# A change to a kernel

A Trainium2 kernel in raw Bass. Each change is traced through the code before it is run; then its result is given, and at the end why.

## The inputs

From the reference program:

~~~python
D_MODEL = 1024
BATCH = 1
SEQ = 256
DEPTH = 2
GRID_W = 64
CTX_LEN = 256
HEAD_DIM = 64
MIX_WIDTH = D_MODEL
RET_WIDTH = MIX_WIDTH // 4
SSD_WIDTH = MIX_WIDTH // 2
NA_WIDTH = MIX_WIDTH - RET_WIDTH - SSD_WIDTH
RET_HEADS = RET_WIDTH // HEAD_DIM
RET_DK = HEAD_DIM
SSD_HEADS = SSD_WIDTH // HEAD_DIM
SSD_HEADDIM = HEAD_DIM
SSD_GROUPS = 2
SSD_STATE = 64
SSD_CONV = 3
NA_HEADS = NA_WIDTH // HEAD_DIM
NA_WIN_ROWS = 8
NA_WIN_COLS = 16
NA_QBLOCK_COLS = 16
NA_KEY_COLS = NA_QBLOCK_COLS + NA_WIN_COLS
SCAN_CHUNK = 128
N_EXPERTS = 16
N_GROUPS = 4
EXPERTS_PER_GROUP = N_EXPERTS // N_GROUPS
TOP_K = 2
D_EXPERT = D_MODEL // 2
ROPE_BASE = 10000.0
EPS = 1e-6
IN_COLS = 4 * RET_WIDTH + 2 * SSD_WIDTH + 2 * SSD_GROUPS * SSD_STATE + 2 * SSD_HEADS + 3 * NA_WIDTH
SSD_XBC = SSD_WIDTH + 2 * SSD_GROUPS * SSD_STATE
SSD_XB = SSD_WIDTH + SSD_GROUPS * SSD_STATE
kernel_name = "hybrid_prefix_retention_ssd_natten_moe"
~~~

The reference program's inputs, by name, type and shape:

~~~text
x: float32 [1, 256, 1024]
c: float32 [1, 1024]
ctx: float32 [1, 256, 1024]
c_ctx: float32 [1024]
w_mod: float32 [2, 1024, 6144]
b_mod: float32 [2, 6144]
norm_mix: float32 [2, 1024]
norm_ffn: float32 [2, 1024]
w_in: float32 [2, 1024, 3088]
w_out: float32 [2, 1024, 1024]
ret_decay_f: float32 [2, 4]
ret_decay_b: float32 [2, 4]
ssd_conv_w: float32 [2, 3, 768]
ssd_conv_b: float32 [2, 768]
ssd_dt_bias_f: float32 [2, 8]
ssd_dt_bias_b: float32 [2, 8]
ssd_a_log_f: float32 [2, 8]
ssd_a_log_b: float32 [2, 8]
ssd_d: float32 [2, 8]
ssd_norm: float32 [2, 512]
na_q_norm: float32 [2, 64]
na_k_norm: float32 [2, 64]
na_rpb: float32 [2, 4, 15, 31]
router_w: float32 [1024, 16]
router_b: float32 [16]
w_gate: float32 [2, 16, 1024, 512]
w_up: float32 [2, 16, 1024, 512]
w_down: float32 [2, 16, 512, 1024]
~~~

## The kernel

This version passes the check below. Parts that the changes do not touch are left out, as marked.

~~~python
from contextlib import ExitStack
from dataclasses import dataclass
import math
import numpy as np
import concourse.bass as bass
from concourse import mybir
F32 = mybir.dt.float32
U32 = mybir.dt.uint32
I32 = mybir.dt.int32
ALU = mybir.AluOpType
ACT = mybir.ActivationFunctionType
AX = mybir.AxisListType
P = 128
D = 1024
KD = D // P
DEPTH = 2
GRID = 64
CTX = 256
SEQ = 256
TOK = CTX + SEQ
NT = TOK // P
HD = 64
RET_H, SSD_H, NA_H = 4, 8, 4
# ... lines 24 to 27 left out
EPS = 1e-6
# ... lines 29 to 38 left out
N_OUT = 2
SLOT = 4096
C_ID, C_LE, C_GT, C_GE, C_LT, C_ONE, C_DRET = (P * i for i in range(7))
# ... lines 42 to 52 left out
def shape_constants():
# ... lines 54 to 64 left out
    for n in range(2):
        t = np.arange(P) + n * P
        for axis, pos in enumerate((t // GRID, t % GRID)):
# ... lines 68 to 78 left out
def trunk(nc, ins, out):
    x, ctx_in = ins["x"], ins["ctx"]
    es = ExitStack()
    with es:
        sems = {}
        def S(name):
            if name not in sems:
                sems[name] = es.enter_context(nc.semaphore(name))
            return sems[name]
        def per_layer(name, l):
            T = len(tiles(l))
            jobs = in_jobs(l)
# ... lines 91 to 97 stand in the diff
                "vw_dve": 6, "st_pe": 6, "h_dve": 6, "mix_tr": KD, "mixT": KD,
                "diag0": len(segs(l)), "row0": len(segs(l)), "diag1": len(segs(l)), "row1": len(segs(l)),
                "ld_rowp": 16, "ld_bias": 16, "ld_nvw": 16, "nv_pe": NT, "nv_act": NT // 2,
            }
            table.update(dict.fromkeys(("sc_pe", "sl_dve", "mret_dve", "v_pool", "y_pe", "comb_dve", "dx_pool", "yz_dve",
                                        "yss_act", "gn_ms", "gn_rs", "na_out"), T))
            table.update(dict.fromkeys(("mf_dve", "mb_pool", "diag_pe"), 2 * T))
            table.update(dict.fromkeys(("s_pe", "mx_dve", "p_act", "pt_pe", "pt_dve", "pv_pe"), NA_H * T))
            table.update({"turn_pe": KD, "turn_act": KD, "f_stored": 16, "chosen_dve": 1, "pos_pe": 1, "rounds_dve": 1, "order_dve": 1})
# ... lines 107 to 113 stand in the diff
        def sb(name, *shape):
            return es.enter_context(nc.sbuf_tensor(name, [P, *shape], F32))
        h = sb("h", NT, D)
        featT = sb("featT", KD, TOK)
        tokA = sb("tokA", NT, D)
        ring = sb("ring", 2, SLOT)
        const = sb("const", N_CONST)
        colp = sb("colp", DEPTH, N_COLP)
        condT = sb("condT", KD, 2)
        silT = sb("silT", KD, 32)
        mod = sb("mod", DEPTH, 48, 2)
        modA = sb("modA", DEPTH, 2, KD, 2)
        rw = sb("rw", KD + 1, NE)
        rb = sb("rb", NE)
        stat = sb("stat", 24)
        stat2 = sb("stat2", 24)
# ... lines 130 to 132 left out
        rounds = es.enter_context(nc.sbuf_tensor("rounds", [P, 2 * DEPTH], I32))
# ... lines 134 to 170 left out
        xpad = carve(6, 2, CTX + 2)
# ... lines 172 to 187 left out
        diag = carve(2, D)
        grow = carve(2, D)
# ... lines 190 to 195 left out
        bias = carve(NA_H, 6, GRID)
# ... lines 197 to 255 left out
        ps = es.enter_context(nc.psum_tensor("ps", [P, 8, 512], F32))
        ident = const[:, C_ID:C_ID + P]
# ... lines 258 to 287 left out
        def tiles(l):
            return list(range(NT)) if l < DEPTH - 1 else [2, 3]
# ... lines 290 to 301 left out
        def cols_needed(l, piece, t):
            full = l < DEPTH - 1 or t >= 2
# ... lines 304 to 311 left out
        def segs(l):
            return [0, 1] if l < DEPTH - 1 else [1]
        def dve_jobs_done(l, name, i):
            jobs = in_jobs(l)
            n = next(n for n, q in enumerate(jobs) if q[0] == name and q[2] == i and q[3] == "D")
# ... lines 317 to 319 left out
        for l in range(DEPTH):
            STREAMS.append([(l, n) for n in range(N_FIRST, N_MOD)]
                           + [(l + 1, n) for n in range(N_FIRST) if l + 1 < DEPTH])
# ... lines 323 to 330 left out
        def mod_copy(l, u):
            if l > 0 and u < mods_in_scan(l):
                return tokA[:, u % 4, 768:768 + mod_width(l)]
            at = 512 * (u % 4)
            return featT.rearrange("p k c -> p (k c)")[:, at:at + mod_width(l)]
# ... lines 336 to 350 left out
        def static_pieces():
            p = []
            for l in range(DEPTH):
                if l == 0:
                    p += [("mod", *q) for q in STREAMS[0]]
                p += [("in", l, n) for n in range(N_IN)]
                p += [("mod", *q) for q in STREAMS[l + 1]]
                p += [("out", l, n) for n in range(N_OUT)]
# ... lines 359 to 362 left out
        def stream_of(piece):
            return next(n for n, q in enumerate(STREAMS) if piece[1:] in q)
# ... lines 365 to 367 left out
        def use_of(piece):
            kind, l, n = piece
            if kind == "mod":
                st = stream_of(piece)
                return "mod_pe", st, (STREAMS[st].index((l, n)) + 1) * 512 // mod_width(st)
            if kind == "in":
                return "in_pe", l, 1 + max(i for i, j in enumerate(in_jobs(l)) if j[0] == IN_PIECES[n][0])
            return "out_pe", l, N_OUT * (len(tiles(l)) - 1) + n + 1
        def before(piece):
            ps_ = static_pieces()
            same = [q for q in ps_[:ps_.index(piece)] if slot_of(q) == slot_of(piece)]
# ... lines 379 to 384 stand in the diff
            T = len(tiles(l))
            return (first * (2 * NT // 4) + n_round * (2 * T // 4) + (q // 4 + 1)) * 16
        def ended(l, first, n_round, n):
# ... lines 388 to 391 left out
        class Plan:
# ... lines 393 to 411 left out
            def unit_of(self, q):
                return next(u for u, qs in enumerate(self.units()) if q in qs)
# ... lines 414 to 425 left out
        PLANS = [Plan(*TIERS[l], ORDERS[l], (NE - 2, NE - 1) if l == DEPTH - 1 else ()) for l in range(DEPTH)]
        assert all(p.small(NE - 1) for p in PLANS)
        for q in PLANS[DEPTH - 1].joined:
            assert PLANS[DEPTH - 1].small(q) and PLANS[DEPTH - 1].ranks[q] == q
# ... lines 430 to 459 left out
        rows_in = [nc.dram_tensor(f"ffn_rows{l}", (P * len(tiles(l)), D), F32, kind="Internal").ap() for l in range(DEPTH)]
        rows_out = [nc.dram_tensor(f"expert_rows{l}", (PLANS[l].no_row() + 1, D), F32, kind="Internal").ap() for l in range(DEPTH)]
        block = es.enter_context(nc.Block())
        @block.sync
        def _(sp):
# ... lines 465 to 481 left out
            def layer_rows(l):
                rp = ins["rowp"]
                sp.dma_start(rowp, bass.AP(rp.tensor, l * N_ROWP, [[0, P], [1, N_ROWP]])).then_inc(S("ld_rowp"), 16)
                sp.dma_start(bias.rearrange("p a b c -> p (a b c)"), ins["bias"][l]).then_inc(S("ld_bias"), 16)
# ... lines 486 to 561 left out
            sp.wait_ge(S("no_row"), 16 * DEPTH)
            for t in range(2):
                sp.wait_ge(S("h_end"), summed(DEPTH - 1, first, R, 1 - t))
# ... lines 565 to 567 left out
        def _(pe):
            mm = nc.tensor.matmul
            tr = nc.tensor.transpose
# ... lines 571 to 580 left out
            def mod_unit(l, u):
                n, c = divmod(u * mod_width(l), 512)
                q = ("mod", *STREAMS[l][n])
# ... lines 584 to 599 left out
            def modulation(l):
                pe.wait_ge(S("sil"), 1)
                for u in range(mod_units(l)):
                    mod_unit(l, u)
# ... lines 604 to 624 stand in the diff
                        w = IN_PIECES[p][2]
                        W = piece(("in", l, p), w)
                    if n == 0 or jobs[n - 1][0] != name and kind != "fold":
# ... lines 628 to 632 left out
                            pe.wait_ge(S("in_dve"), upto("in_dve", l, d))
                    bank = ps[:, n % 4, :]
                    if kind == "f":
# ... lines 636 to 641 stand in the diff
                        for k in range(KD):
                            g = 32 * (k % 4)
                            o = mm(bank[g:g + 32, :], W[:, k, 240:272], featT[:, k, :], start=k < 4, stop=k >= 4)
# ... lines 645 to 648 left out
                    else:
                        lo, hi = cols_needed(l, name, i)
                        for k in range(KD):
                            o = mm(bank[:, lo:hi], featT[:, k, P * i:P * i + P], W[:, k, lo:hi],
# ... lines 653 to 660 left out
            def turn_scan_operands(l):
                pe.wait_ge(S("in_dve"), upto("in_dve", l, dve_jobs_done(l, "ret_qk", NT - 1)))
                for n, f in enumerate((4, 0, 1, 2, 3)):
# ... lines 664 to 667 left out
                    for t in range(NT):
                        i = tr(ps[:, 4 + n % 2, P * t:P * t + P], src[:, P * t:P * t + P], ident)
                    i.then_inc(S("x_tr"), 1)
                for t in range(NT):
# ... lines 672 to 675 left out
                    for b in range(0 if full else 2, 4):
                        i = tr(ps[:, 6 + t % 2, P * b:P * b + P], qk[:, t, P * b:P * b + P], ident)
                    i.then_inc(S("ret_tr"), 1)
            def turn_na_operands(l):
# ... lines 680 to 682 left out
                for t in range(NT):
# ... lines 684 to 687 left out
                    for b in range(0 if full else 2, 4):
                        i = tr(ps[:, 6 + t % 2, P * b:P * b + P], nqk[:, t, P * b:P * b + P], ident)
                    i.then_inc(S("naT_tr"), 1)
            def decay_sums(l):
# ... lines 692 to 694 left out
                for n, (tri, a) in enumerate(((LE, f), (GE, b), (GT, f), (LT, b))):
                    mm(ps[:, 4, 48 * n:48 * n + 48], tri, a, start=True, stop=True)
                mm(ps[:, 4, 192:288], ONE, Aall[:, :, :], start=True, stop=True).then_inc(S("cum_pe"), 1)
            def states(l):
                pe.wait_ge(S("x_evac"), upto("x_evac", l, 5))
                pe.wait_ge(S("ret_evac"), upto("ret_evac", l, NT))
                for n, (d, t) in enumerate(STATE_STEPS):
# ... lines 702 to 774 left out
            def scan(l):
# ... lines 776 to 782 left out
                for n, t in enumerate(tiles(l)):
                    scan_tile(l, n, t)
            def na_values(l, ts):
                pe.wait_ge(S("ld_nvw"), upto("ld_nvw", l, 16))
                for t in ts:
                    for k in range(KD):
                        i = mm(ps[:, 6 + t // 2, 256 * (t % 2):256 * (t % 2) + 256], featT[:, k, P * t:P * t + P], nvw[:, k, :],
                               start=k == 0, stop=k == KD - 1)
                    i.then_inc(S("nv_pe"), 1)
            def attention(l):
                un = att_units(l)
                pe.wait_ge(S("comb_dve"), upto("comb_dve", l, len(tiles(l))))
                def scores(n):
                    t, hd = un[n]
                    s = slice(64 * (hd % 2), 64 * (hd % 2) + 64)
                    keys = TOK if t >= 2 else CTX
# ... lines 799 to 803 left out
                    if lat:
                        j = 2 - 2 * (t - 2)
                        pe.wait_ge(S("ld_bias"), upto("ld_bias", l, 16))
                        i = mm(ps[:, n % 2, CTX:TOK], ident, bias[:, hd, j:j + 4, :], start=False, stop=True)
                    i.then_inc(S("s_pe"), 1)
                def turn(n):
# ... lines 810 to 814 left out
                    for b in range(nk):
                        i = tr(ps[:, 2 + n % 2, P * b:P * b + P], Pm[:, n % 2, P * b:P * b + P], ident)
# ... lines 817 to 844 left out
            def output(l):
                ts = tiles(l)
                pe.wait_ge(S("na_out"), upto("na_out", l, len(ts)))
                for k in range(KD):
                    if k >= 2:
                        pe.wait_ge(S("mixT"), upto("mixT", l, k - 1))
                    for t in ts:
                        i = tr(ps[:, 6 + k % 2, P * t:P * t + P], tokA[:, t, P * k:P * k + P], ident)
# ... lines 853 to 855 left out
                pe.wait_ge(S("mod_evac"), upto("mod_evac", l + 1, 1))
                n = 0
                for half in range(N_OUT):
# ... lines 859 to 864 stand in the diff
                            pe.wait_ge(S("res_dve"), upto("res_dve", l, n - 1))
                        for k in range(KD):
                            i = mm(ps[:, 4 + n % 2, :], featT[:, k, P * t:P * t + P], piece(p)[:, k, :],
# ... lines 868 to 877 stand in the diff
                               start=True, stop=True)
# ... lines 879 to 886 stand in the diff
                for k in range(KD):
                    g = 32 * (k % 4)
                    i = mm(ps[g:g + 32, 0, P * ts[0]:TOK], rw[:, k:k + 2, :], featT[:, k, P * ts[0]:TOK],
# ... lines 890 to 896 left out
            def turn_back(l):
                for k in range(KD):
# ... lines 899 to 902 left out
                    for t in tiles(l):
                        i = tr(ps[:, 4 + k % 4, P * t:P * t + P], featT[:, k, P * t:P * t + P], ident)
# ... lines 905 to 911 left out
            def experts(l):
# ... lines 913 to 922 left out
                def turn_x(r, u):
# ... lines 924 to 926 left out
                    for k in range(KD):
                        o = tr(ps[:, 5 + k // 4, P * (k % 4):P * (k % 4) + P], gathered[u % 2][:, P * k:P * k + P], ident)
# ... lines 929 to 955 left out
                def turn_h(r, q):
# ... lines 957 to 959 left out
                    for b in range(plan.columns(q) // P):
                        o = tr(ps[:, 2, P * b:P * b + P], hp[:, P * b:P * b + P], ident)
# ... lines 962 to 986 left out
                def turn_slots(r):
                    pe.wait_ge(S("row_steps"), r.all * 23 + (n_round * 4 + 26))
                    pe.wait_ge(S("who_dve"), r.heads + (len(units) + 1))
                    for j in range(2):
                        for i in range(T):
                            c = P * (T * j + i)
                            o = tr(ps[:, 7, c:c + P], slot_gate[:, j, i, :], ident)
                    o.then_inc(S("join_pe"), 1)
                def join(r, q):
# ... lines 996 to 998 left out
                    for i in range(T):
                        for half in range(2):
                            s = slice(64 * half, 64 * half + 64)
# ... lines 1002 to 1005 left out
                pe.wait_ge(S("row1"), upto("row1", l, len(segs(l))))
# ... lines 1007 to 1011 left out
                with pe.Fori(0, R) as n_round:
# ... lines 1013 to 1031 left out
                        if plan.joined and q == NE - 4:
                            turn_slots(r)
                    down(r, NE - 1)
                    for q in plan.joined:
# ... lines 1036 to 1049 stand in the diff
                experts(l)
        @block.scalar
        def _(act):
            A = nc.scalar.activation
# ... lines 1054 to 1062 left out
            def mod_rows(l, units):
                for u in units:
                    act.wait_ge(S("mod_pe"), upto("mod_pe", l, u + 1))
                    A(mod_copy(l, u), mod_row(l, u), ACT.Identity).then_inc(S("mod_row"), 1)
            def square_rows(l, which, ts):
                for t in ts:
# ... lines 1069 to 1082 stand in the diff
                    i.then_inc(S(which + "_evac"), 1)
            def project(l):
                jobs = in_jobs(l)
                act.wait_ge(S("pad_zero"), upto("pad_zero", l, 1))
                for n, (name, kind, i, eng) in enumerate(jobs):
# ... lines 1088 to 1099 left out
                    if kind == "f":
                        if l < DEPTH - 1 or i != 5:
                            A(xpad[:, i, :, 1:CTX + 1], heads(bank, 2), ACT.Identity).then_inc(S("in_act"), 1)
                        else:
                            A(xpad[:, i, 1, 1:CTX + 1], bank[:, CTX:TOK], ACT.Identity).then_inc(S("in_act"), 1)
                    elif kind == "dt":
                        A(dtT, bank, ACT.Identity).then_inc(S("in_act"), 1)
                    elif name == "ret_vg":
                        o = A(ret(XV[:, i, :], HD).rearrange("p g (j c) -> p j g c", j=2),
                              bank[:, 0:256].rearrange("p (j g c) -> p j g c", j=2, g=2), ACT.Identity)
                        if i in tiles(l):
                            o = A(tokA[:, i, 0:256], bank[:, 256:512], ACT.Silu)
                        o.then_inc(S("in_act"), 1)
                    else:
                        A(tokA[:, i, 256:768], bank, ACT.Silu).then_inc(S("in_act"), 1)
                    if (name, i) == ("z", tiles(l)[len(tiles(l)) // 2 - 1]):
                        turn_na_operands(l)
            def convolved(l):
                for n, f in enumerate((4, 5, 0, 1, 2, 3)):
                    act.wait_ge(S("conv_dve"), upto("conv_dve", l, n + 1))
                    dst = xT[:, f, :] if f < 4 else BCT[:, f - 4, :]
                    if f == 5 and l == DEPTH - 1:
                        dst = dst[:, CTX:TOK]
# ... lines 1123 to 1130 left out
            def turn_scan_operands(l):
                for n, f in enumerate((4, 0, 1, 2, 3)):
# ... lines 1133 to 1136 left out
                    A(dst, src, ACT.Identity).then_inc(S("x_evac"), 1)
                for t in range(NT):
                    lo = 0 if t in tiles(l) else 2
                    act.wait_ge(S("ret_tr"), upto("ret_tr", l, t + 1))
                    A(retT[:, lo:4, P * t:P * t + P], heads(ps[:, 6 + t % 2, :], 4)[:, lo:4, :],
                      ACT.Identity).then_inc(S("ret_evac"), 1)
            def turn_na_operands(l):
                for t in range(NT):
                    lo = 0 if t in tiles(l) else 2
                    act.wait_ge(S("naT_tr"), upto("naT_tr", l, t + 1))
                    A(naT[:, lo:4, P * t:P * t + P], heads(ps[:, 6 + t % 2, :], 4)[:, lo:4, :],
                      ACT.Identity).then_inc(S("naT_evac"), 1)
            def softplus(l):
# ... lines 1150 to 1152 left out
                link(A(dta[:, :, :], dta[:, :, :], ACT.Exp, scale=-1.0))
                A(dta[:, :, :], dta[:, :, :], ACT.Ln, bias=1.0).then_inc(S("dt_ln"), 1)
            def scan(l):
# ... lines 1156 to 1169 left out
                for n in range(len(ts)):
# ... lines 1171 to 1173 left out
                    A(heads(sq, 2), ssd(line(y2), HD), ACT.Square,
                      accum_out=stat[:, 8 + n:9 + n]).then_inc(S("yss_act"), 1)
# ... lines 1176 to 1178 left out
            def na_values(l):
                for b in range(NT // 2):
                    act.wait_ge(S("nv_pe"), upto("nv_pe", l, 2 * b + 2))
                    A(nav[:, 2 * b:2 * b + 2, :], heads(ps[:, 6 + b, :], 2), ACT.Identity).then_inc(S("nv_act"), 1)
            def attention(l):
                for n, (t, hd) in enumerate(att_units(l)):
                    keys = TOK if t >= 2 else CTX
# ... lines 1186 to 1188 left out
                    A(Pm[:, n % 2, 0:keys], ps[:, n % 2, 0:keys], ACT.Exp, bias=nmx[:, n:n + 1],
                      accum_out=nsum[:, n:n + 1]).then_inc(S("p_act"), 1)
                    mod_rows(l + 1, mod_at(l + 1, "unit", n))
            def mixT(l):
                ts = tiles(l)
                lo, hi = P * ts[0], P * ts[-1] + P
                for k in range(KD):
                    act.wait_ge(S("mix_tr"), upto("mix_tr", l, k + 1))
                    A(featT[:, k, lo:hi], ps[:, 6 + k % 2, lo:hi], ACT.Identity).then_inc(S("mixT"), 1)
            def gate_rows(l, which):
                act.wait_ge(S(f"row{which}_pe"), upto(f"row{which}_pe", l, 1))
                for seg in segs(l):
                    A(grow[:, seg, :], flat(2 * seg, 1024), ACT.Identity).then_inc(S(f"row{which}"), 1)
            def affinities(l):
# ... lines 1203 to 1205 left out
                A(affT[:, P * ts[0]:TOK], ps[:, 0, P * ts[0]:TOK], ACT.Identity).then_inc(S("rt_act"), 1)
            def sigmoids(l):
                ts = tiles(l)
                act.wait_ge(S("rt_tr"), upto("rt_tr", l, 1))
# ... lines 1210 to 1216 stand in the diff
                    A(tokA[:, ts[0]:NT, P * k:P * k + P], heads(ps[:, 4 + k % 4, :], NT)[:, ts[0]:NT, :],
                      ACT.Identity).then_inc(S("turn_act"), 1)
                act.wait_ge(S("turn_act"), upto("turn_act", l, KD))
                act.dma_start(rows_in[l].rearrange("(t p) d -> p t d", p=P), tokA[:, ts[0]:NT, :]
                              ).then_inc(S("f_stored"), 16)
            def experts(l):
# ... lines 1223 to 1228 left out
                def turned_x(r, u):
# ... lines 1230 to 1232 left out
                    A(XT[:, u % 2, :, :], heads(flat(5, 1024), KD), ACT.Identity).then_inc(S("xT_act"), 1)
# ... lines 1234 to 1239 left out
                def turned_h(r, q):
# ... lines 1241 to 1245 left out
                    A(H_[:, 0:n, :], heads(ps[:, 2, 0:P * n], n), ACT.Identity).then_inc(S("hT_act"), 1)
# ... lines 1247 to 1259 left out
                with act.Fori(0, R) as n_round:
# ... lines 1261 to 1263 left out
                    for q in range(NE):
# ... lines 1265 to 1274 left out
                        if plan.joined and q == NE - 4:
                            act.wait_ge(S("join_pe"), n_round * 3 + 1)
                            A(slot_rows.rearrange("p j t s -> p (j t s)"), ps[:, 7, :], ACT.Identity).then_inc(S("slots_act"), 1)
                    if not plan.joined:
                        store(r, NE - 1)
                    for i in range(0 if plan.joined else T):
                        t = t0 + i
                        act.wait_ge(S(f"back{2 * i % 4}"), backs(l, 2 * i, first, n_round))
                        A(tokA[:, t, :], back[2 * i % 4], ACT.Identity, scale=gate2[:, 1, t:t + 1]).then_inc(S("half_act"), 1)
            for l in range(DEPTH):
                if l == 0:
                    act.wait_ge(S("ld_h"), 32)
                square_rows(l, "a", range(NT))
# ... lines 1288 to 1290 left out
                project(l)
                scan(l)
                na_values(l)
# ... lines 1294 to 1300 stand in the diff
                turn_back(l)
                experts(l)
        @block.vector
        def _(dve):
# ... lines 1305 to 1313 left out
            def modulation(l):
                dve.wait_ge(S("ld_colp"), 16 * DEPTH)
                dve.wait_ge(S("mod_turned"), upto("mod_turned", l, 1))
                parts = []
                for m in sorted({m for m, _ in STREAMS[l]}):
                    mine = [n for n, q in enumerate(STREAMS[l]) if q[0] == m]
# ... lines 1320 to 1322 left out
                for m, lo, hi, at in parts:
                    i = V.tensor_tensor(mod[:, m, lo:hi, :], cols[:, at:at + hi - lo, :],
                                        spread(colp[:, m, L_BMOD + lo:L_BMOD + hi], 2), ALU.add)
                after(i, "mod_evac", l, 1)
                for m, lo, hi, at in parts:
                    for which, c in ((0, L_NMIX), (1, L_NFFN)):
                        b = 24 * which + 8
                        if lo <= b < hi:
                            i = V.scalar_tensor_tensor(modA[:, m, which, :, :], mod[:, m, b:b + 8, :], 1.0,
                                                       spread(colp[:, m, c:c + 8], 2), ALU.add, ALU.mult)
                i.then_inc(S("modA"), 1)
            def norm_rows(l, which, ts):
                n = len(ts)
                for m, group in enumerate(norm_groups(ts)):
                    a = slice(group[0], group[-1] + 1)
                    dve.wait_ge(S(which + "_sq"), upto(which + "_sq", l, n if m else n - 1))
                    V.tensor_scalar(stat2[:, a], stat[:, a], 1.0 / D, EPS, ALU.mult, ALU.add
                                    ).then_inc(S(which + "_ms"), 1)
                for m, group in enumerate(norm_groups(ts)):
                    dve.wait_ge(S(which + "_rs"), upto(which + "_rs", l, m + 1))
                    for t in group:
                        V.tensor_scalar(tokA[:, t, :], h[:, t, :], stat2[:, t:t + 1], None, ALU.mult
                                        ).then_inc(S(which + "_hn"), 1)
# ... lines 1346 to 1354 stand in the diff
                    i.then_inc(S(which + "_evac_dve"), 1)
            def project(l):
                jobs = in_jobs(l)
                for n, (name, kind, i, eng) in enumerate(jobs):
                    if eng != "D":
# ... lines 1360 to 1379 left out
            def convolve(l):
                for n, f in enumerate((4, 5, 0, 1, 2, 3)):
                    dve.wait_ge(S("in_act"), upto("in_act", l, n + 1 + (n >= 2)))
                    full = l < DEPTH - 1 or f != 5
                    dst = heads(xT[:, f, :] if f < 4 else BCT[:, f - 4, :], 2)
                    sg = slice(0, 2) if full else slice(1, 2)
                    w = [colp[:, l, L_CW + 3 * f + j:L_CW + 3 * f + j + 1] for j in range(3)]
                    src = [xpad[:, f, sg, j:j + CTX] for j in range(3)]
# ... lines 1388 to 1392 left out
            def na_squares(l):
# ... lines 1394 to 1400 left out
                V.tensor_scalar(rs[:, :, 4:8], rs[:, :, 4:8], 1.0 / HD, EPS, ALU.mult, ALU.add)
                V.tensor_scalar(rs[:, ts[0]:NT, 0:4], rs[:, ts[0]:NT, 0:4], 1.0, HD * EPS, ALU.mult, ALU.add
# ... lines 1403 to 1503 left out
            def scan_tail(l, n):
# ... lines 1505 to 1508 left out
                V.tensor_tensor(y2s, ys, heads(tokA[:, t, 256:768], 2), ALU.mult).then_inc(S("yz_dve"), 1)
# ... lines 1510 to 1517 left out
                V.tensor_scalar(var, var, 1.0 / HD, EPS, ALU.mult, ALU.add)
                dve.wait_ge(S("yss_act"), upto("yss_act", l, n + 1))
                V.tensor_scalar(stat2[:, 20:21], stat[:, 8 + n:9 + n], 1.0 / (SSD_H * HD), EPS, ALU.mult, ALU.add
                                ).then_inc(S("gn_ms"), 1)
            def scan_gate(l, n):
# ... lines 1523 to 1526 left out
                var = heads(stat2[:, 16:20], 2)
                dve.wait_ge(S("gn_rs"), upto("gn_rs", l, n + 1))
                V.scalar_tensor_tensor(heads(tokA[:, t, 256:768], 2), y2s, stat2[:, 20:21],
                                       heads(rowp[:, R_NORM:R_NORM + 512], 2), ALU.mult, ALU.mult)
                link(V.tensor_tensor(yr, yr, spread2(var, HD), ALU.mult))
                g = tokA[:, t, 0:256].rearrange("p (j g c) -> p g j c", j=2, g=2)
# ... lines 1533 to 1544 left out
            def attention(l):
                un = att_units(l)
                def maximum(n):
                    keys = TOK if un[n][0] >= 2 else CTX
# ... lines 1549 to 1558 left out
                def normalise(tile):
                    t = tiles(l)[tile]
                    c = slice(NA_H * tile, NA_H * tile + NA_H)
                    dve.wait_ge(S("pv_pe"), upto("pv_pe", l, NA_H * (tile + 1)))
                    link(V.reciprocal(nrec[:, c], nsum[:, c]))
                    o = V.tensor_tensor(heads(tokA[:, t, 768:1024], NA_H), heads(ps[:, 4 + 2 * (tile % 2), 0:256], NA_H),
# ... lines 1565 to 1575 left out
            def gate_diag(l, which):
                for seg in segs(l):
                    c = 24 * which + 16
                    V.tensor_tensor(heads(diag[:, seg, :], KD), repeat(ident, KD),
                                    spread(mod[:, l, c:c + 8, seg], P), ALU.mult).then_inc(S(f"diag{which}"), 1)
            def residual(l):
                dve.wait_ge(S("row0"), upto("row0", l, len(segs(l))))
# ... lines 1583 to 1585 left out
                for t in ts:
                    for half in range(N_OUT):
                        c = slice(512 * half, 512 * half + 512)
                        dve.wait_ge(S("out_pe"), upto("out_pe", l, n + 1))
# ... lines 1590 to 1595 stand in the diff
                t0 = ts[0]
                dve.wait_ge(S("ld_rb"), 16)
                V.memset(key[:, 0:1], 2.0 ** 20)
                V.memset(key[:, 1:2], 2.0 ** 19)
# ... lines 1600 to 1665 left out
            def assign(l):
# ... lines 1667 to 1700 left out
                V.tensor_scalar(rounds[:, DEPTH + l:DEPTH + l + 1], few[:, 1:2], -1.0, None, ALU.add).then_inc(S("rounds_dve"), 1)
# ... lines 1702 to 1709 left out
            def experts(l):
# ... lines 1711 to 1804 left out
                def add_rows(n_round):
                    for i in range(T):
# ... lines 1807 to 1809 left out
                        V.scalar_tensor_tensor(tokA[:, t, :], back[q % 4], gate2[:, 0, t:t + 1], tokA[:, t, :], ALU.mult, ALU.add
                                               ).then_inc(S("both_dve"), 1)
                        dve.wait_ge(S("both_dve"), ended(l, first, n_round, i + 1))
                        V.tensor_tensor(tokA[:, t, :], tokA[:, t, :], grow[:, t // 2, :], ALU.mult).then_inc(S("gated_dve"), 1)
                        dve.wait_ge(S("gated_dve"), ended(l, first, n_round, i + 1))
                        V.tensor_tensor(h[:, t, :], h[:, t, :], tokA[:, t, :], ALU.add).then_inc(S("h_end"), 1)
                dve.wait_ge(S("row1"), upto("row1", l, len(segs(l))))
# ... lines 1817 to 1854 left out
            for l in range(DEPTH):
                norm_rows(l, "a", range(NT))
# ... lines 1857 to 1860 left out
                na_scale(l)
                scan(l)
                attention(l)
# ... lines 1864 to 1870 stand in the diff
                experts(l)
        @block.gpsimd
        def _(pool):
# ... lines 1874 to 1881 left out
            def rope(l):
                for n, t in enumerate((2, 3)):
# ... lines 1884 to 1890 left out
                    for half in range(2):
                        o, s = slice(16 * half, 16 * half + 16), slice(16 - 16 * half, 32 - 16 * half)
# ... lines 1893 to 1933 left out
            def scan_tail(l, n):
                pool.wait_ge(S("gn_ms"), upto("gn_ms", l, n + 1))
                rsqrt(stat2[:, 16:21], 5).then_inc(S("gn_rs"), 1)
# ... lines 1937 to 1984 left out
            for l in range(DEPTH):
# ... lines 1986 to 1989 left out
                for c in (0, CTX + 1):
                    i = G.memset(xpad[:, :, :, c:c + 1], 0.0)
                i.then_inc(S("pad_zero"), 1)
                for m, group in enumerate(norm_groups(range(NT))):
                    pool.wait_ge(S("a_ms"), upto("a_ms", l, m + 1))
                    rsqrt(stat2[:, group[0]:group[-1] + 1], len(group)).then_inc(S("a_rs"), 1)
# ... lines 1996 to 2005 left out
                for n in range(len(ts)):
                    skip_part(l, n)
                    if n + 1 < len(ts):
# ... lines 2009 to 2015 stand in the diff
_RAW = ["x", "ctx", "router_w", "router_b"]
def _lines(w):
    return np.ascontiguousarray(np.swapaxes(w.reshape(*w.shape[:-2], -1, P, w.shape[-1]), -3, -2)
                                ).reshape(*w.shape[:-2], P, -1)
def _bias(rpb):
# ... lines 2021 to 2024 left out
    out = np.zeros((DEPTH, 2, GRID, NA_H, 6, GRID), np.float32)
# ... lines 2026 to 2028 left out
    return out.reshape(DEPTH, P, -1)
def _layout(i):
# ... lines 2031 to 2035 left out
    for k, n in (("w_mod", N_MOD), ("w_out", N_OUT)):
        w = np.asarray(i[k])
        a[k] = _lines(np.swapaxes(w.reshape(DEPTH, D, n, 512), 1, 2))
    w_in = np.asarray(i["w_in"])
    for n, (_, c, w) in enumerate(IN_PIECES):
        a[f"w_in{n}"] = _lines(w_in[:, :, c:c + w])
    a["bias"] = _bias(np.asarray(i["na_rpb"]))
# ... lines 2043 to 2047 left out
    cw = cw.reshape(DEPTH, 3, 6, P).transpose(0, 3, 2, 1).reshape(DEPTH, P, 18)
# ... lines 2049 to 2052 left out
    qn = np.broadcast_to(g("na_q_norm")[:, None], (DEPTH, NA_H, HD)).reshape(DEPTH, -1)
    kn = np.broadcast_to(g("na_k_norm")[:, None], (DEPTH, NA_H, HD)).reshape(DEPTH, -1)
# ... lines 2055 to 2060 left out
def kernel(**inputs):
# ... lines 2062 to 2067 left out
    out = nc.dram_tensor("out_0", (SEQ, D), F32, kind="ExternalOutput").ap()
    trunk(nc, ins, out)
    r = _run(nc, [arrays], core_ids=[0])
    return r.results[0]["out_0"].reshape(1, SEQ, D)
~~~

## The check

Each version is built for the chip and then run in the instruction-level simulator with its race detector on. The run must end, and the outputs must be finite and agree with the reference within bounds. A version can fail by a data race, a semaphore race, a deadlock, NaN or inf, wrong values, a read of memory that it has not written, or a refusal by the build. The simulator fills memory that was never written with NaN and refuses most reads of bytes that still belong to an earlier tile.

## Change 1, to the kernel above

~~~diff
--- before.py
+++ after.py
@@ -91,7 +91,7 @@
             a, d = emptied(jobs, len(jobs))
             table = {
                 "mod_pe": mod_units(l), "mod_row": mod_units(l), "in_pe": len(jobs), "in_act": a, "in_dve": d, "out_pe": N_OUT * T, "res_dve": N_OUT * T,
-                "a_sq": NT, "a_hn": NT, "a_tr": KD, "a_evac": KD // 2, "a_evac_dve": KD // 2, "f_sq": T, "f_hn": T, "f_tr": KD, "f_evac": KD // 2, "f_evac_dve": KD // 2,
+                "a_sq": NT, "a_hn": NT, "a_tr": KD, "a_evac": KD // 2, "a_evac_dve": KD // 2, "f_sq": T, "f_hn": T, "f_tr": KD + f_turned(l) // 2, "f_evac": (KD + f_turned(l)) // 2, "f_evac_dve": (KD + f_turned(l)) // 2, "f_ms": len(f_groups(l)), "f_rs": len(f_groups(l)),
                 "conv_dve": 6, "conv_act": 6, "x_tr": 5, "x_evac": 5, "ret_tr": NT, "ret_evac": NT, "rope": 2,
                 "na_sq": NT, "na_ss": NT, "na_norm": NT, "naT_tr": NT, "naT_evac": NT,
                 "rf_dve": T + 1, "rb_pool": T + 1, "seg_pe": T + 1, "e_act": T + 1,
@@ -107,7 +107,7 @@
             table.update(dict.fromkeys(("mod_turned", "mod_evac", "modA", "pad_zero", "na_ms", "na_rs",
                                         "dt_abs", "dt_ln", "nA_act", "loga", "cum_pe", "ex_act", "row0_pe",
                                         "row1_pe", "rt_pe", "rt_act", "rt_tr", "rt_sig"), 1))
-            table.update(dict.fromkeys(("a_ms", "a_rs", "f_ms", "f_rs"), 2))
+            table.update(dict.fromkeys(("a_ms", "a_rs"), 2))
             return table[name]
         def upto(name, l, n):
             return n + sum(per_layer(name, m) for m in range(l))
@@ -379,6 +379,10 @@
             return same[-1] if same else None
         def joined_sum(i):
             return flat(5 * i, 1024)
+        def f_groups(l):
+            return [[0, 1], [2], [3]] if l < DEPTH - 1 else [[2], [3]]
+        def f_turned(l):
+            return KD if l < DEPTH - 1 else 0
         def norm_groups(ts):
             return [list(ts)[:-1], list(ts)[-1:]]
         def backs(l, q, first, n_round):
@@ -604,21 +608,28 @@
                     if u == 1:
                         norm_transpose(l, "a", range(NT), range(4))
                 mod_end(l)
+            def tiles_turned(l):
+                for t in range(NT):
+                    pe.wait_ge(S("a_hn"), upto("a_hn", l, t + 1))
+                    for k in range(KD):
+                        c = CTX * (k % 2) + P * (t % 2)
+                        i = tr(ps[:, 4 * (t // 2) + k // 2, c:c + P], tokA[:, t, P * k:P * k + P], ident)
+                        if t % 2 == 1 and k % 2 == 1:
+                            i.then_inc(S("a_tr"), 1)
             def norm_transpose(l, which, ts, blocks=range(KD)):
-                pe.wait_ge(S(which + "_hn"), upto(which + "_hn", l, len(ts)))
+                pe.wait_ge(S(which + "_hn"), upto(which + "_hn", l, len(ts) if which == "a" else len(tiles(l))))
                 if which == "f":
                     pe.wait_ge(S("row1"), upto("row1", l, len(segs(l))))
                 for k in blocks:
                     if k >= 4:
                         name = which + ("_evac" if k % 2 == 0 else "_evac_dve")
-                        pe.wait_ge(S(name), upto(name, l, (k - 4) // 2 + 1))
+                        ahead = f_turned(l) // 2 if which == "f" else 0
+                        pe.wait_ge(S(name), upto(name, l, ahead + (k - 4) // 2 + 1))
                     for j, t in enumerate(ts):
                         i = tr(ps[:, 1 + k % 4, P * t:P * t + P], tokA[:, t, P * k:P * k + P], ident)
                     i.then_inc(S(which + "_tr"), 1)
             def project(l):
                 jobs = in_jobs(l)
-                pe.wait_ge(S("a_evac"), upto("a_evac", l, KD // 2))
-                pe.wait_ge(S("a_evac_dve"), upto("a_evac_dve", l, KD // 2))
                 for n, (name, kind, i, _) in enumerate(jobs):
                     if kind != "fold":
                         p = [q[0] for q in IN_PIECES].index(name)
@@ -636,6 +647,10 @@
                         c = P * (i % 4)
                         lo = 0 if (l < DEPTH - 1 or i != 5) else CTX
                         for k in range(KD):
+                            if n == 0:
+                                of_act = (k if l == 0 else k // 2) % 2 == 0
+                                evac = "a_evac" if of_act else "a_evac_dve"
+                                pe.wait_ge(S(evac), upto(evac, l, k // 2 + 1 if l == 0 else 2 * (k // 4) + k % 2 + 1))
                             o = mm(bank[:, lo:TOK], W[:, k, c:c + P], featT[:, k, lo:TOK],
                                    start=k == 0, stop=k == KD - 1)
                     elif kind == "dt":
@@ -859,6 +874,8 @@
                     p = ("out", l, half)
                     pe.wait_ge(S(f"piece{slot_of(p)}"), landed(p))
                 for t in ts:
+                    if f_turned(l) and t == ts[-1]:
+                        context_turned(l)
                     for half in range(N_OUT):
                         p = ("out", l, half)
                         if n >= 2:
@@ -868,10 +885,22 @@
                                    start=k == 0, stop=k == KD - 1)
                         i.then_inc(S("out_pe"), 1)
                         n += 1
+            def context_turned(l):
+                pe.wait_ge(S("row0"), upto("row0", l, len(segs(l))))
+                pe.wait_ge(S("f_hn"), upto("f_hn", l, 2))
+                for k in range(KD):
+                    for t in range(2):
+                        c = 256 * (k % 2) + P * t
+                        i = tr(ps[:, k // 2, c:c + P], tokA[:, t, P * k:P * k + P], ident)
+                    if k % 2 == 1:
+                        i.then_inc(S("f_tr"), 1)
             def gate_rows(l, which):
                 pe.wait_ge(S(f"diag{which}"), upto(f"diag{which}", l, len(segs(l))))
                 if which == 1:
                     pe.wait_ge(S("row0"), upto("row0", l, len(segs(l))))
+                    if f_turned(l):
+                        pe.wait_ge(S("f_evac"), upto("f_evac", l, f_turned(l) // 2))
+                        pe.wait_ge(S("f_evac_dve"), upto("f_evac_dve", l, f_turned(l) // 2))
                 for seg in segs(l):
                     for hf in range(2):
                         i = mm(ps[:, 2 * seg + hf, :], ONE, diag[:, seg, 512 * hf:512 * hf + 512],
@@ -879,8 +908,8 @@
                 i.then_inc(S(f"row{which}_pe"), 1)
             def router(l):
                 ts = tiles(l)
-                pe.wait_ge(S("f_evac"), upto("f_evac", l, KD // 2))
-                pe.wait_ge(S("f_evac_dve"), upto("f_evac_dve", l, KD // 2))
+                pe.wait_ge(S("f_evac"), upto("f_evac", l, (KD + f_turned(l)) // 2))
+                pe.wait_ge(S("f_evac_dve"), upto("f_evac_dve", l, (KD + f_turned(l)) // 2))
                 pe.wait_ge(S("ld_rw"), 16)
                 pe.wait_ge(S("zeroed"), 2)
                 pe.wait_ge(S("row1"), upto("row1", l, len(segs(l))))
@@ -1036,14 +1065,17 @@
                         join(r, q)
             modulation(0)
             for l in range(DEPTH):
-                norm_transpose(l, "a", range(NT), range(4 if l == 0 else 0, KD))
+                if l == 0:
+                    norm_transpose(l, "a", range(NT), range(4, KD))
+                else:
+                    tiles_turned(l)
                 project(l)
                 scan(l)
                 na_values(l, range(NT - 1))
                 attention(l)
                 output(l)
                 gate_rows(l, 1)
-                norm_transpose(l, "f", tiles(l))
+                norm_transpose(l, "f", [2, 3])
                 router(l)
                 turn_back(l)
                 places(l)
@@ -1069,14 +1101,30 @@
                     if which == "a" and l > 0:
                         act.wait_ge(S("h_end"), summed(l - 1, *rounds_run[l - 1], NT - 1 - t))
                     elif which == "f":
-                        act.wait_ge(S("res_dve"), upto("res_dve", l, N_OUT * (t - ts[0] + 1)))
+                        act.wait_ge(S("res_dve"), upto("res_dve", l, N_OUT * (t - tiles(l)[0] + 1)))
                     A(tokA[:, t, :], h[:, t, :], ACT.Square, accum_out=stat[:, t:t + 1]).then_inc(S(which + "_sq"), 1)
+            def context_evac(l):
+                act.wait_ge(S("modA"), upto("modA", l + 1, 1))
+                for k in (0, 1, 4, 5):
+                    act.wait_ge(S("f_tr"), upto("f_tr", l, k // 2 + 1))
+                    A(featT[:, k, 0:CTX], ps[:, k // 2, 256 * (k % 2):256 * (k % 2) + CTX], ACT.Identity,
+                      scale=modA[:, l, 1, k, 0:1], bias=mod[:, l, 24 + k, 0:1]).then_inc(S("f_evac"), 1)
             def norm_evac(l, which, ts):
                 m = 0 if which == "a" else 1
                 act.wait_ge(S("modA"), upto("modA", l + m, 1))
+                if which == "a" and l > 0:
+                    for seg in range(2):
+                        for k in (0, 1, 4, 5):
+                            act.wait_ge(S("a_tr"), upto("a_tr", l, 4 * seg + k // 2 + 1))
+                            c = slice(CTX * seg, CTX * seg + CTX)
+                            i = A(featT[:, k, c], ps[:, 4 * seg + k // 2, CTX * (k % 2):CTX * (k % 2) + CTX], ACT.Identity,
+                                  scale=modA[:, l, m, k, seg:seg + 1], bias=mod[:, l, 24 * m + k, seg:seg + 1])
+                            if seg == 1:
+                                i.then_inc(S("a_evac"), 1)
+                    return
                 for k in range(0, KD, 2):
-                    act.wait_ge(S(which + "_tr"), upto(which + "_tr", l, k + 1))
-                    for seg in (segs(l) if which == 'f' else [0, 1]):
+                    act.wait_ge(S(which + "_tr"), upto(which + "_tr", l, (f_turned(l) // 2 if which == "f" else 0) + k + 1))
+                    for seg in ([1] if which == "f" else [0, 1]):
                         c = slice(CTX * seg, CTX * seg + CTX)
                         i = A(featT[:, k, c], ps[:, 1 + k % 4, c], ACT.Identity,
                               scale=modA[:, l, m, k, seg:seg + 1], bias=mod[:, l, 24 * m + k, seg:seg + 1])
@@ -1210,7 +1258,7 @@
                 A(aff[:, ts[0]:NT, :], heads(ps[:, 1, NE * ts[0]:NE * NT], len(ts)), ACT.Sigmoid).then_inc(S("rt_sig"), 1)
             def turn_back(l):
                 ts = tiles(l)
-                act.wait_ge(S("f_tr"), upto("f_tr", l, KD))
+                act.wait_ge(S("f_tr"), upto("f_tr", l, KD + f_turned(l) // 2))
                 sigmoids(l)
                 for k in range(KD):
                     act.wait_ge(S("turn_pe"), upto("turn_pe", l, k + 1))
@@ -1294,7 +1342,10 @@
                 attention(l)
                 mixT(l)
                 gate_rows(l, 0)
-                square_rows(l, "f", tiles(l))
+                square_rows(l, "f", tiles(l)[:-1])
+                if f_turned(l):
+                    context_evac(l)
+                square_rows(l, "f", tiles(l)[-1:])
                 gate_rows(l, 1)
                 norm_evac(l, "f", tiles(l))
                 affinities(l)
@@ -1346,9 +1397,19 @@
             def norm_evac(l, which):
                 m = 0 if which == "a" else 1
                 dve.wait_ge(S("modA"), upto("modA", l + m, 1))
+                if which == "a" and l > 0:
+                    for seg in range(2):
+                        for k in (2, 3, 6, 7):
+                            dve.wait_ge(S("a_tr"), upto("a_tr", l, 4 * seg + k // 2 + 1))
+                            c = slice(CTX * seg, CTX * seg + CTX)
+                            i = V.tensor_scalar(featT[:, k, c], ps[:, 4 * seg + k // 2, CTX * (k % 2):CTX * (k % 2) + CTX], modA[:, l, m, k, seg:seg + 1],
+                                                mod[:, l, 24 * m + k, seg:seg + 1], ALU.mult, ALU.add)
+                            if seg == 1:
+                                i.then_inc(S("a_evac_dve"), 1)
+                    return
                 for k in range(1, KD, 2):
-                    dve.wait_ge(S(which + "_tr"), upto(which + "_tr", l, k + 1))
-                    for seg in (segs(l) if which == "f" else [0, 1]):
+                    dve.wait_ge(S(which + "_tr"), upto(which + "_tr", l, (f_turned(l) // 2 if which == "f" else 0) + k + 1))
+                    for seg in ([1] if which == "f" else [0, 1]):
                         c = slice(CTX * seg, CTX * seg + CTX)
                         i = V.tensor_scalar(featT[:, k, c], ps[:, 1 + k % 4, c], modA[:, l, m, k, seg:seg + 1],
                                             mod[:, l, 24 * m + k, seg:seg + 1], ALU.mult, ALU.add)
@@ -1590,6 +1651,24 @@
                         link(V.tensor_tensor(Pm[:, n % 2, :], grow[:, t // 2, c], ps[:, 4 + n % 2, :], ALU.mult))
                         V.tensor_tensor(h[:, t, c], h[:, t, c], Pm[:, n % 2, :], ALU.add).then_inc(S("res_dve"), 1)
                         n += 1
+                    for m, group in enumerate(f_groups(l)):
+                        if group[-1] == t:
+                            norm_group(l, m, group)
+                    if f_turned(l) and t == ts[-2]:
+                        context_evac(l)
+            def norm_group(l, m, group):
+                a = slice(group[0], group[-1] + 1)
+                dve.wait_ge(S("f_sq"), upto("f_sq", l, group[-1] - tiles(l)[0] + 1))
+                V.tensor_scalar(stat2[:, a], stat[:, a], 1.0 / D, EPS, ALU.mult, ALU.add).then_inc(S("f_ms"), 1)
+                dve.wait_ge(S("f_rs"), upto("f_rs", l, m + 1))
+                for t in group:
+                    V.tensor_scalar(tokA[:, t, :], h[:, t, :], stat2[:, t:t + 1], None, ALU.mult).then_inc(S("f_hn"), 1)
+            def context_evac(l):
+                dve.wait_ge(S("modA"), upto("modA", l + 1, 1))
+                for k in (2, 3, 6, 7):
+                    dve.wait_ge(S("f_tr"), upto("f_tr", l, k // 2 + 1))
+                    V.tensor_scalar(featT[:, k, 0:CTX], ps[:, k // 2, 256 * (k % 2):256 * (k % 2) + CTX],
+                                    modA[:, l, 1, k, 0:1], mod[:, l, 24 + k, 0:1], ALU.mult, ALU.add).then_inc(S("f_evac_dve"), 1)
             def route(l):
                 ts = tiles(l)
                 T = len(ts)
@@ -1864,7 +1943,6 @@
                 modulation(l + 1)
                 gate_diag(l, 0)
                 residual(l)
-                norm_rows(l, "f", tiles(l))
                 norm_evac(l, "f")
                 route(l)
                 assign(l)
@@ -2009,7 +2087,7 @@
                         scan_head(l, n + 1)
                     else:
                         scan_tail(l, n)
-                for m, group in enumerate(norm_groups(ts)):
+                for m, group in enumerate(f_groups(l)):
                     pool.wait_ge(S("f_ms"), upto("f_ms", l, m + 1))
                     rsqrt(stat2[:, group[0]:group[-1] + 1], len(group)).then_inc(S("f_rs"), 1)
                 first, R = experts(l, R if l else 0)
~~~

### Trace

1. Hunks in order.
- `per_layer`: `f_tr` = KD + f_turned//2 (12 for l=0, 8 for l=1). `f_evac` and `f_evac_dve` = 8 and 4. `f_ms` and `f_rs` = 3 and 2.
- Helpers: `f_groups` and `f_turned`.
- PE: `tiles_turned` (banks 0-7, `a_tr`), changed waits in `norm_transpose`, `project` waits per k in job 0, `context_turned` (banks 0-3, `f_tr`) inside `output`, waits in `gate_rows` 1 and `router`, main loop.
- ACT: `square_rows` index, `context_evac`, a split `norm_evac`, `turn_back` wait, main loop.
- DVE: split `norm_evac`, `norm_group` and `context_evac` inside `residual`, `norm_rows` "f" removed.
- Pool: `rsqrt` over `f_groups`.

2. Are the totals consistent for l=0? `context_turned` increments `f_tr` at odd k: 4. `norm_transpose(l, "f", [2, 3])` adds 8, making 12. ACT `context_evac` covers k 0,1,4,5 (4), then k 0,2,4,6 (4), making 8. DVE is the same with 2,3,6,7 and 1,3,5,7. `f_hn`: groups [0,1],[2],[3] give 4. `f_ms` is 3, and Pool loops over 3 groups. For l=1: `f_tr` 8, evacs 4 each, `f_ms` 2. All agree with the table, so `upto` bases in layer 1 hold.

3. Can the new chain in `output` lock, l=0? PE issues n=0..5 for tiles 0,1,2, each with n>=2 waiting `res_dve` n-1. DVE finishes tile 1 (`res_dve` 4), then `norm_group` 0 waits `f_sq` 2. ACT squares tiles 0,1 on `res_dve` 2 and 4. DVE posts `f_ms` 1, Pool answers `f_rs` 1, and `f_hn` becomes 2. PE's n=5 needs `res_dve` 4, already posted. DVE does tile 2 (`res_dve` 6), `f_sq` 3, `f_rs` 2, then `context_evac` waits `f_tr` 2 and 4. PE at t=3 waits `row0` and `f_hn` 2 only, then posts `f_tr`. ACT has squared tile 2 and waits `f_tr` too; neither evacuation feeds `context_turned`. PE goes on to n=6 (`res_dve` 5) and n=7 (`res_dve` 6), DVE takes tile 3, ACT squares tile 3 at `res_dve` 8, DVE passes `f_sq` 4. No cycle.

4. Do the transposes collide in banks 0-3? The previous content is row 0's broadcast, read by ACT into `grow`. `pe.wait_ge(S("row0"), ...)` covers it. Bank for k is k//2, columns 256*(k%2)+128*t. The reader takes `ps[:, k // 2, 256 * (k % 2):...]`, the same place. ACT reads banks 0 and 2, DVE banks 1 and 3, each after the odd k's last transpose, when PE has moved to the next bank. Output matmuls use banks 4 and 5. The PSUM rule, no two engines in one bank and quadrant, is kept. `gate_rows(l, 1)` rewrites banks 0-3 only after `f_evac` 4 and `f_evac_dve` 4.

5. Does `context_evac` overwrite `featT` under readers? It writes columns 0:256. Matmuls for tiles 0,1 read these and precede the transposes in the PE queue; the Trainium skill states in the TensorE page that matmuls start and complete in program order, so `f_tr` covers them. The t=3 matmuls read columns 384:512, disjoint. The `mixT` writes were waited by PE before it read them.

6. Same-engine reads in `norm_group`: `h[:, t, :]` was written by DVE just before. ACT posts `f_sq` only after `res_dve` N_OUT*(t+1), and DVE waits `f_sq`, so the write has completed. `stat2` is returned through `f_rs`. `tokA[:, t, :]` holds the squares until `f_sq`. For l=1 the index `t - tiles(l)[0] + 1` gives `res_dve` 2 for tile 2 and 4 for tile 3. With the old `ts[0]` and the slice [3] it would have given 2; the changed line prevents that.

7. Is `grow` replaced early? ACT `gate_rows(l, 1)` stands after the last square, which waits every `res_dve`. Where `gate_diag(l, 1)` is called is left out; the printed PE waits on `diag1` are unchanged.

8. The modulation values: `context_evac` reads `modA[:, l, 1, k, 0:1]` and `mod[:, l, 24 + k, 0:1]` after `modA` at `upto(..., l + 1, 1)`. DVE runs `modulation(l + 1)` before `residual`. The segment is 0 for context, the same values as the former seg loop. PSUM input with [P,1] scalars is legal on both engines.

9. Latent half of "f": transposes of k go to bank 1+k%4. The first `f_hn` wait is 4 for l=0, after all DVE reads of banks 4 and 5, and `row1` clears banks 1-3. For k=4, bank 1: `ahead` 4 plus 1 gives `f_evac` 5, the ACT k=0 evacuation. k=7, bank 4: `f_evac_dve` 4+2=6, DVE's k=3. Readers wait `f_tr` 4+k+1; k=0 gives 5, k=7 gives 12. `router` waits 8 and 8. `turn_back` on ACT waits 12 before rewriting `tokA`, so the context transposes' reads are done too.

10. `tiles_turned`, l=1. t=0 waits `a_hn` 1, then writes banks 0-3. Could expert readers still hold those banks, or banks 5-7, which the old code did not use here? `a_hn` 1 comes from DVE after its experts code and after `a_sq` 3; ACT posts `a_sq` after its own experts code. Both readers are past. Increments occur at t=1 (k=1,3,5,7) and t=3: 8 = KD. Seg 0 evacuation k=0 waits 1, bank 0; seg 1 k=0 waits 5, bank 4; k=7 waits 8, bank 7. Columns are 256*(k%2)+128*(t%2), matching. While ACT reads bank 0, PE is in bank 1 or later, and t=2 starts at bank 4. ACT has banks 0,2,4,6 and DVE 1,3,5,7.

11. The waits removed from `project`. In job 0, l=1: k=0 waits `a_evac` 1, k=1 2, k=2 `a_evac_dve` 1, k=3 2, k=4 `a_evac` 3, k=7 `a_evac_dve` 4. Each increment is on seg 1, behind all seg 0 work of that strict FIFO engine, so both column halves are ready. For l=0: k=0 `a_evac` 1, k=1 `a_evac_dve` 1, k=7 `a_evac_dve` 4, matching the alternating evacuation. After job 0 all eight are in.

12. Bank 0 is job 0's output. For l=1 only ACT seg 0 reads it, before `a_evac` 1. For l=0, `norm_transpose` uses banks 1-4, and its k=7 wait already puts DVE past `modulation(0)`. Job 1 uses bank 1 after all evacuations.

13. These waits exist only under `kind == "f"` with n==0. `in_jobs` is left out. `convolve` takes feature 4 at `in_act` 1, so the first ACT job is an "f" job with i=4, hence lo=0. Printed lines do not contradict job 0 being it.

14. Closures: `f_turned`, `context_turned`, `norm_group` are defined before the calls run. Pool's rsqrt ranges [0,1],[2],[3] match the DVE groups. No buffer is added.

15. Weighing: counts, banks and operand order all close on printed lines. The riskiest new access is job 0 reading `featT` and writing bank 0 during evacuation, closed by `pe.wait_ge(S(evac), ...)` provided job 0 is of kind "f". Next is `context_turned` on banks 0-3, closed by the `row0` wait and the two evac waits in `gate_rows`. Left-out waits on `f_*` names remain a small doubt. The forecast is that the version passes.

Verdict before the run: it passes the check (chance of passing: 84 in 100).

### Result

The version passed the check. It also gave the right result on a Trainium2 chip.

## Why change 1 passed

A near version failed with a data race:

~~~text
PsumBankConflict: PSUM bank conflict (core 0): Activation READ(ps) and the earlier PE WRITE(ps) both use PSUM bank 0, partitions 0-31, and nothing orders them: the earlier instruction is PE instruction #1011 and engine Activation is only synchronized with PE instructions through #1009.
Prior Instruction I-2795 :  PE Matmult out=[dt.float32@ps_set+384:[[4096, 128], [1, 128]]] in=[dt.float32@const_set:[[1332, 128], [1, 128]], dt.float32@tokA_set+1152:[[4096, 128], [1, 128]]] start_tensor_calc=True stop_tensor_calc=True is_transpose=True tile_size=(128, 128) tile_position=(0, 0)  update:S[f_tr]++1
[cut]
~~~

From that version to this one (the hunks that bear on the fault; 7 others are left out):

~~~diff
--- before.py
+++ after.py
@@ -92,5 +92,5 @@
             table = {
                 "mod_pe": mod_units(l), "mod_row": mod_units(l), "in_pe": len(jobs), "in_act": a, "in_dve": d, "out_pe": N_OUT * T, "res_dve": N_OUT * T,
-                "a_sq": NT, "a_hn": NT, "a_tr": KD if l == 0 else 2 * KD, "a_evac": KD // 2, "a_evac_dve": KD // 2, "f_sq": T, "f_hn": T, "f_tr": KD + f_turned(l), "f_evac": (KD + f_turned(l)) // 2, "f_evac_dve": (KD + f_turned(l)) // 2, "f_ms": len(f_groups(l)), "f_rs": len(f_groups(l)),
+                "a_sq": NT, "a_hn": NT, "a_tr": KD, "a_evac": KD // 2, "a_evac_dve": KD // 2, "f_sq": T, "f_hn": T, "f_tr": KD + f_turned(l) // 2, "f_evac": (KD + f_turned(l)) // 2, "f_evac_dve": (KD + f_turned(l)) // 2, "f_ms": len(f_groups(l)), "f_rs": len(f_groups(l)),
                 "conv_dve": 6, "conv_act": 6, "x_tr": 5, "x_evac": 5, "ret_tr": NT, "ret_evac": NT, "rope": 2,
                 "na_sq": NT, "na_ss": NT, "na_norm": NT, "naT_tr": NT, "naT_evac": NT,
@@ -891,5 +893,6 @@
                         c = 256 * (k % 2) + P * t
                         i = tr(ps[:, k // 2, c:c + P], tokA[:, t, P * k:P * k + P], ident)
-                    i.then_inc(S("f_tr"), 1)
+                    if k % 2 == 1:
+                        i.then_inc(S("f_tr"), 1)
             def gate_rows(l, which):
                 pe.wait_ge(S(f"diag{which}"), upto(f"diag{which}", l, len(segs(l))))
@@ -1103,6 +1106,6 @@
             def context_evac(l):
                 act.wait_ge(S("modA"), upto("modA", l + 1, 1))
-                for k in range(0, KD, 2):
-                    act.wait_ge(S("f_tr"), upto("f_tr", l, k + 1))
+                for k in (0, 1, 4, 5):
+                    act.wait_ge(S("f_tr"), upto("f_tr", l, k // 2 + 1))
                     A(featT[:, k, 0:CTX], ps[:, k // 2, 256 * (k % 2):256 * (k % 2) + CTX], ACT.Identity,
                       scale=modA[:, l, 1, k, 0:1], bias=mod[:, l, 24 + k, 0:1]).then_inc(S("f_evac"), 1)
@@ -1663,6 +1666,6 @@
             def context_evac(l):
                 dve.wait_ge(S("modA"), upto("modA", l + 1, 1))
-                for k in range(1, KD, 2):
-                    dve.wait_ge(S("f_tr"), upto("f_tr", l, k + 1))
+                for k in (2, 3, 6, 7):
+                    dve.wait_ge(S("f_tr"), upto("f_tr", l, k // 2 + 1))
                     V.tensor_scalar(featT[:, k, 0:CTX], ps[:, k // 2, 256 * (k % 2):256 * (k % 2) + CTX],
                                     modA[:, l, 1, k, 0:1], mod[:, l, 24 + k, 0:1], ALU.mult, ALU.add).then_inc(S("f_evac_dve"), 1)
~~~

The easiest place to break is the early context turn, where two feature blocks share one bank. In `context_turned`, `ps[:, k // 2, c:c + P]` puts k=0 and k=1 in bank 0, at columns 0 to 255 and 256 to 511.

The near version ran `i.then_inc(S("f_tr"), 1)` after every k, so Activation could start k=0 at `f_tr` 1 while PE was still writing k=1. The message shows this pair. The PE write at `ps_set+384` with input `tokA_set+1152` is t=1, k=1 (1024+128). Activation was ordered only through #1009, which matches t=1, k=0, two transposes before #1011.

Disjoint columns do not help. The PSUM page of the Trainium skill makes bank and 32-partition quadrant the unit of collision.

Now `if k % 2 == 1:` posts only when the bank is complete, and readers wait for `k // 2 + 1`. Activation takes `(0, 1, 4, 5)`, banks 0 and 2. Vector takes `(2, 3, 6, 7)`, banks 1 and 3. That split also removes an Activation and Vector overlap in one bank, which the near version's even and odd division allowed (not run). The table's `KD + f_turned(l) // 2` matches the 4+8 increments of layer 0. Before banks 0 to 3 are rewritten, `gate_rows(l, 1)` waits for four evacuations from each engine.

The trace in hindsight. Step 4 decided it: it named the bank, the columns, the signal after the odd k and the Activation and Vector bank split. The last two are what the near version lacked; its banks and columns were the same. Recounted: `f_tr` 12 and 8, `f_evac` 8 and 4, job 0 waits up to 4 per engine. Step 13 inferred from `convolve` that job 0 is of kind "f", since `in_jobs` is left out. Step 5's wait on the `mixT` writes, step 12's order of Vector's `modulation(0)` and step 7's place of `gate_diag(l, 1)` also rest on left-out lines. The pass and the correct chip result leave no sign of a fault in any of them.

To carry over. When a change packs two transposed blocks into one PSUM bank, check that the semaphore count a reader waits for is reached only after the last write to that bank, and that one engine alone reads it or something orders the engines that do, since disjoint columns give no protection.
